# Context norm phase: squares, shift-and-round and low-part subtraction done in two halves of the channel chunks, with per-half semaphore counts

A Trainium2 kernel in raw Bass, reviewed for correctness before it was run.

## The reference

~~~python
import math
import jax
import jax.numpy as jnp
from jax import lax
import numpy as np
D_MODEL = 1024
BATCH = 1
SEQ = 2048
DEPTH = 1
GRID_W = 64
CTX_LEN = 256
N_HEADS = 8
HEAD_DIM = 64
D_ATTN = N_HEADS * HEAD_DIM
D_HYENA = 512
HYENA_ORDER = 2
FILTER_HIDDEN = 64
POS_BANDS = 16
POS_FEATS = 1 + 2 * POS_BANDS
DECAY_TARGET = 1e-2
DECAY_FAST_PCT = 0.3
DECAY_SLOW_PCT = 1.5
D_FF = 2816
CONV_WIDTH = 3
WIN_ROWS = 8
WIN_COLS = 16
ROPE_BASE = 10000.0
RMS_EPS = 1e-6
N_BRANCHES = 2
N_MOD = 6
D_IN = 3 * D_ATTN + (HYENA_ORDER + 1) * D_HYENA + N_BRANCHES * D_MODEL
kernel_name = 'hybrid_na_hyena_convffn_dit_block'
def rmsnorm(x, g):
    xf = x.astype(jnp.float32)
    y = xf * lax.rsqrt(jnp.mean(xf * xf, axis=-1, keepdims=True) + RMS_EPS)
    return (y * g.astype(jnp.float32)).astype(x.dtype)
def adaln(cvec, w, b, n_chunks):
    m = (jax.nn.silu(cvec) @ w + b)[:, None, :]
    return jnp.split(m, n_chunks, axis=-1)
def modulate(x, shift, scale):
    return x * (1 + scale) + shift
def heads(t):
    return t.reshape(t.shape[0], t.shape[1], N_HEADS, HEAD_DIM)
def split_proj(p):
    q = p[..., :D_ATTN]
    k = p[..., D_ATTN:2 * D_ATTN]
    v = p[..., 2 * D_ATTN:3 * D_ATTN]
    hy = p[..., 3 * D_ATTN:3 * D_ATTN + (HYENA_ORDER + 1) * D_HYENA]
    gl = p[..., 3 * D_ATTN + (HYENA_ORDER + 1) * D_HYENA:]
    return q, k, v, hy, gl
def dwconv(u, w, b):
    pad = CONV_WIDTH // 2
    L = u.shape[1]
    up = jnp.pad(u, ((0, 0), (pad, pad), (0, 0)))
    return sum(up[:, j:j + L] * w[j] for j in range(CONV_WIDTH)) + b
def axial_rope(t):
    L, Dh = t.shape[1], t.shape[3]
    pos = jnp.arange(L)
    row = (pos // GRID_W).astype(jnp.float32)
    col = (pos % GRID_W).astype(jnp.float32)
    n_pairs = Dh // 4
    inv_freq = ROPE_BASE ** (-jnp.arange(n_pairs, dtype=jnp.float32) / n_pairs)
    def rot(u, p):
        ang = p[:, None] * inv_freq[None, :]
        cos = jnp.cos(ang)[None, :, None, :].astype(t.dtype)
        sin = jnp.sin(ang)[None, :, None, :].astype(t.dtype)
        u1, u2 = u[..., :n_pairs], u[..., n_pairs:]
        return jnp.concatenate([u1 * cos - u2 * sin, u2 * cos + u1 * sin], axis=-1)
    half = Dh // 2
    return jnp.concatenate([rot(t[..., :half], row), rot(t[..., half:], col)], axis=-1)
def neighbourhood_attention(q_rot, k_rot, v, q_plain, k_ctx, v_ctx, rpb):
    B, S, H, Dh = q_rot.shape
    rows = S // GRID_W
    win_r = min(WIN_ROWS, rows)
    n_nb = win_r * GRID_W
    scale = Dh ** -0.5
    def grid(t):
        return t.reshape(B, rows, GRID_W, H, Dh)
    k_grid, v_grid = grid(k_rot), grid(v)
    q_rows = jnp.moveaxis(grid(q_rot), 1, 0)
    qp_rows = jnp.moveaxis(grid(q_plain), 1, 0)
    qc = jnp.arange(GRID_W)[:, None]
    kc = jnp.arange(GRID_W)[None, :]
    c_start = jnp.clip(qc - WIN_COLS // 2, 0, GRID_W - WIN_COLS)
    col_in = (kc >= c_start) & (kc < c_start + WIN_COLS)
    dc_idx = jnp.clip(kc - qc, 1 - WIN_COLS, WIN_COLS - 1) + (WIN_COLS - 1)
    band_mask = jnp.broadcast_to(col_in[:, None, :], (GRID_W, win_r, GRID_W)).reshape(GRID_W, n_nb)
    def one_row(args):
        r, q_r, qp_r = args
        r_start = jnp.clip(r - win_r // 2, 0, rows - win_r)
        kb = lax.dynamic_slice_in_dim(k_grid, r_start, win_r, axis=1).reshape(B, n_nb, H, Dh)
        vb = lax.dynamic_slice_in_dim(v_grid, r_start, win_r, axis=1).reshape(B, n_nb, H, Dh)
        dr_idx = r_start + jnp.arange(win_r) - r + (WIN_ROWS - 1)
        bias = rpb[:, dr_idx[None, :, None], dc_idx[:, None, :]].reshape(H, GRID_W, n_nb)
        s_nb = jnp.einsum('bqhd,bkhd->bhqk', q_r, kb).astype(jnp.float32) * scale + bias.astype(jnp.float32)
        s_nb = jnp.where(band_mask, s_nb, -jnp.inf)
        s_cx = jnp.einsum('bqhd,bchd->bhqc', qp_r, k_ctx).astype(jnp.float32) * scale
        probs = jax.nn.softmax(jnp.concatenate([s_nb, s_cx], axis=-1), axis=-1).astype(v.dtype)
        return (jnp.einsum('bhqk,bkhd->bqhd', probs[..., :n_nb], vb)
                + jnp.einsum('bhqc,bchd->bqhd', probs[..., n_nb:], v_ctx))
    out = lax.map(one_row, (jnp.arange(rows), q_rows, qp_rows))
    return jnp.moveaxis(out, 0, 1).reshape(B, S, H * Dh)
def context_attention(q, k, v):
    B, C, H, Dh = q.shape
    s = jnp.einsum('bqhd,bkhd->bhqk', q, k).astype(jnp.float32) * (Dh ** -0.5)
    p = jax.nn.softmax(s, axis=-1).astype(v.dtype)
    return jnp.einsum('bhqk,bkhd->bqhd', p, v).reshape(B, C, H * Dh)
def hyena_filter(L, w1, b1, w2, b2, w3, b3, sin_freq, decay):
    pos = jnp.arange(L, dtype=jnp.float32)
    t = pos / max(L - 1, 1)
    bands = jnp.linspace(1e-4, POS_BANDS - 1, POS_BANDS, dtype=jnp.float32)
    ang = (2.0 * math.pi / L) * pos[:, None] * bands[None, :]
    z = jnp.concatenate([t[:, None], jnp.cos(ang), -jnp.sin(ang)], axis=-1)
    h = jnp.sin(sin_freq[0] * (z @ w1 + b1))
    h = jnp.sin(sin_freq[1] * (h @ w2 + b2))
    h = (h @ w3 + b3).reshape(L, 2, D_HYENA)
    h = (h * jnp.exp(-t[:, None, None] * jnp.abs(decay)[None])).astype(jnp.float32)
    k_circ = jnp.concatenate([h[:, 0], jnp.zeros((1, D_HYENA), jnp.float32), h[:0:-1, 1]], axis=0)
    return k_circ / jnp.sum(jnp.abs(k_circ), axis=0, keepdims=True)
def long_conv(u, k_circ, skip):
    L = u.shape[1]
    uf = u.astype(jnp.float32)
    spec = jnp.fft.rfft(uf, n=2 * L, axis=1) * jnp.fft.rfft(k_circ, axis=0)[None]
    y = jnp.fft.irfft(spec, n=2 * L, axis=1)[:, :L]
    return (y + uf * skip.astype(jnp.float32)).astype(u.dtype)
def hyena_branch(hy, conv_w, conv_b, k_circ, skip):
    x0, x1, v = jnp.split(dwconv(hy, conv_w, conv_b), HYENA_ORDER + 1, axis=-1)
    return x0 * long_conv(x1 * v, k_circ, skip)
def merge_branches(y_na, y_hy, gate_logits, w_o_na, w_o_hy, w_out):
    g_na, g_hy = jnp.split(jax.nn.sigmoid(gate_logits), N_BRANCHES, axis=-1)
    return (g_na * (y_na @ w_o_na) + g_hy * (y_hy @ w_o_hy)) @ w_out
def conv_ffn(h, w_up, conv_w, conv_b, w_down):
    u = dwconv(h @ w_up, conv_w, conv_b)
    a, val = jnp.split(u, 2, axis=-1)
    return (jax.nn.gelu(a) * val) @ w_down
def setup_inputs(seed: int = 0) -> dict:
    key = jax.random.key(seed)
    keys = jax.random.split(key, 32)
    counter = [0]
    def nk():
        k = keys[counter[0]]
        counter[0] += 1
        return k
    def nrm(shape, scale):
        return jax.random.normal(nk(), shape, jnp.float32) * scale
    L = DEPTH
    decay_lo = -math.log(DECAY_TARGET) / DECAY_SLOW_PCT
    decay_hi = -math.log(DECAY_TARGET) / DECAY_FAST_PCT
    return {
        'x': nrm((BATCH, SEQ, D_MODEL), 1.0),
        'c': nrm((BATCH, D_MODEL), 1.0),
        'ctx': nrm((BATCH, CTX_LEN, D_MODEL), 1.0),
        'c_ctx': nrm((D_MODEL,), 1.0),
        'w_mod': nrm((L, D_MODEL, N_MOD * D_MODEL), 0.5 * D_MODEL ** -0.5),
        'b_mod': nrm((L, N_MOD * D_MODEL), 0.02),
        'norm_mix_pre': 1.0 + nrm((L, D_MODEL), 0.1),
        'norm_mix_post': 1.0 + nrm((L, D_MODEL), 0.1),
        'norm_ffn_pre': 1.0 + nrm((L, D_MODEL), 0.1),
        'norm_ffn_post': 1.0 + nrm((L, D_MODEL), 0.1),
        'w_in': nrm((L, D_MODEL, D_IN), D_MODEL ** -0.5),
        'b_in': nrm((L, D_IN), 0.02),
        'na_rpb': nrm((L, N_HEADS, 2 * WIN_ROWS - 1, 2 * WIN_COLS - 1), 0.2),
        'hy_conv_w': nrm((L, CONV_WIDTH, (HYENA_ORDER + 1) * D_HYENA), CONV_WIDTH ** -0.5),
        'hy_conv_b': nrm((L, (HYENA_ORDER + 1) * D_HYENA), 0.02),
        'hy_filt_w1': nrm((L, POS_FEATS, FILTER_HIDDEN), POS_FEATS ** -0.5),
        'hy_filt_b1': nrm((L, FILTER_HIDDEN), 0.02),
        'hy_filt_w2': nrm((L, FILTER_HIDDEN, FILTER_HIDDEN), FILTER_HIDDEN ** -0.5),
        'hy_filt_b2': nrm((L, FILTER_HIDDEN), 0.02),
        'hy_filt_w3': nrm((L, FILTER_HIDDEN, 2 * D_HYENA), FILTER_HIDDEN ** -0.5),
        'hy_filt_b3': nrm((L, 2 * D_HYENA), 0.02),
        'hy_sin_freq': 1.0 + nrm((L, 2, FILTER_HIDDEN), 0.1),
        'hy_decay': jax.random.uniform(nk(), (L, 2, D_HYENA), jnp.float32, decay_lo, decay_hi),
        'hy_skip': nrm((L, D_HYENA), 1.0),
        'w_o_na': nrm((L, D_ATTN, D_MODEL), D_ATTN ** -0.5),
        'w_o_hy': nrm((L, D_HYENA, D_MODEL), D_HYENA ** -0.5),
        'w_out': nrm((L, D_MODEL, D_MODEL), D_MODEL ** -0.5),
        'ffn_w_up': nrm((L, D_MODEL, 2 * D_FF), D_MODEL ** -0.5),
        'ffn_conv_w': nrm((L, CONV_WIDTH, 2 * D_FF), CONV_WIDTH ** -0.5),
        'ffn_conv_b': nrm((L, 2 * D_FF), 0.02),
        'ffn_w_down': nrm((L, D_FF, D_MODEL), D_FF ** -0.5),
    }
def reference(x, c, ctx, c_ctx, w_mod, b_mod, norm_mix_pre, norm_mix_post, norm_ffn_pre, norm_ffn_post,
              w_in, b_in, na_rpb, hy_conv_w, hy_conv_b, hy_filt_w1, hy_filt_b1, hy_filt_w2, hy_filt_b2,
              hy_filt_w3, hy_filt_b3, hy_sin_freq, hy_decay, hy_skip, w_o_na, w_o_hy, w_out,
              ffn_w_up, ffn_conv_w, ffn_conv_b, ffn_w_down):
    seq_lat = x.shape[1]
    seq_ctx = ctx.shape[1]
    for layer in range(DEPTH):
        update_ctx = layer + 1 < DEPTH
        w_in_l, b_in_l = w_in[layer], b_in[layer]
        filt_params = (hy_filt_w1[layer], hy_filt_b1[layer], hy_filt_w2[layer], hy_filt_b2[layer],
                       hy_filt_w3[layer], hy_filt_b3[layer], hy_sin_freq[layer], hy_decay[layer])
        out_params = (w_o_na[layer], w_o_hy[layer], w_out[layer])
        ffn_params = (ffn_w_up[layer], ffn_conv_w[layer], ffn_conv_b[layer], ffn_w_down[layer])
        sh_mix, sc_mix, g_mix, sh_ffn, sc_ffn, g_ffn = adaln(c, w_mod[layer], b_mod[layer], N_MOD)
        n_ctx_mod = N_MOD if update_ctx else 2
        ctx_mod = adaln(c_ctx[None, :], w_mod[layer][:, :n_ctx_mod * D_MODEL],
                        b_mod[layer][:n_ctx_mod * D_MODEL], n_ctx_mod)
        hc = modulate(rmsnorm(ctx, norm_mix_pre[layer]), ctx_mod[0], ctx_mod[1])
        if update_ctx:
            q_c, k_c, v_c, hy_c, gl_c = split_proj(hc @ w_in_l + b_in_l)
        else:
            k_c, v_c = jnp.split(hc @ w_in_l[:, D_ATTN:3 * D_ATTN] + b_in_l[D_ATTN:3 * D_ATTN], 2, axis=-1)
        k_c, v_c = heads(k_c), heads(v_c)
        h = modulate(rmsnorm(x, norm_mix_pre[layer]), sh_mix, sc_mix)
        q, k, v, hy, gl = split_proj(h @ w_in_l + b_in_l)
        q, k, v = heads(q), heads(k), heads(v)
        y_na = neighbourhood_attention(axial_rope(q), axial_rope(k), v, q, k_c, v_c, na_rpb[layer])
        y_hy = hyena_branch(hy, hy_conv_w[layer], hy_conv_b[layer], hyena_filter(seq_lat, *filt_params), hy_skip[layer])
        x = x + g_mix * rmsnorm(merge_branches(y_na, y_hy, gl, *out_params), norm_mix_post[layer])
        h = modulate(rmsnorm(x, norm_ffn_pre[layer]), sh_ffn, sc_ffn)
        x = x + g_ffn * rmsnorm(conv_ffn(h, *ffn_params), norm_ffn_post[layer])
        if update_ctx:
            yc_na = context_attention(heads(q_c), k_c, v_c)
            yc_hy = hyena_branch(hy_c, hy_conv_w[layer], hy_conv_b[layer], hyena_filter(seq_ctx, *filt_params), hy_skip[layer])
            ctx = ctx + ctx_mod[2] * rmsnorm(merge_branches(yc_na, yc_hy, gl_c, *out_params), norm_mix_post[layer])
            hc = modulate(rmsnorm(ctx, norm_ffn_pre[layer]), ctx_mod[3], ctx_mod[4])
            ctx = ctx + ctx_mod[5] * rmsnorm(conv_ffn(hc, *ffn_params), norm_ffn_post[layer])
    return x
_drawn_inputs = setup_inputs
def setup_inputs(seed=0):
    import zlib
    import numpy as np
    out = dict(_drawn_inputs(seed))
    spreads = {}
    factors = {'ctx': 13.873,
     'b_in': 5.269,
     'na_rpb': 8.0,
     'hy_conv_b': 5.646,
     'hy_filt_w1': 4.97,
     'hy_filt_b1': 8.0,
     'hy_filt_w2': 4.628,
     'hy_filt_b2': 8.0,
     'hy_filt_w3': 4.31,
     'hy_filt_b3': 64.0,
     'hy_sin_freq': 8.0,
     'hy_decay': 46.223,
     'ffn_conv_b': 7.394}
    for name, (base, spread) in spreads.items():
        noise = np.random.default_rng([zlib.crc32(name.encode()), seed]).standard_normal(out[name].shape)
        drawn = base * np.exp(spread * noise) if base else spread * noise
        out[name] = jnp.asarray(drawn.astype(out[name].dtype))
    for name, factor in factors.items():
        out[name] = (out[name] * factor).astype(out[name].dtype)
    return out
~~~

## The kernel before

This version passed the check below.

Parts that the change does not touch are left out, as marked.

~~~python
from contextlib import ExitStack
import concourse.bass as bass
import numpy as np
from concourse import mybir
F32 = mybir.dt.float32
F32R = mybir.dt.float32r
ALU = mybir.AluOpType
ACT = mybir.ActivationFunctionType
AX = mybir.AxisListType
ds = bass.ds
P = 128
D_MODEL, SEQ, CTX_LEN = 1024, 2048, 256
KD = D_MODEL // P
N_HEADS, HEAD_DIM, GRID_W = 8, 64, 64
ROWS = SEQ // GRID_W
D_ATTN, D_HYENA, D_FF = 512, 512, 2816
WIN_ROWS, WIN_COLS = 8, 16
KH = D_HYENA // P
FF_CHUNKS = D_FF // P
FILTER_HIDDEN, POS_BANDS = 64, 16
RMS_EPS = 1e-6
MASKED = -1e30
BANK = 512
Q0, K0, V0, HY0, GATE0, IN_CHUNKS = 0, 4, 8, 12, 24, 40
X00 = HY0 + 2 * KH
MOD_CHUNKS = 48
SH_MIX, SC_MIX, G_MIX, SH_FFN, SC_FFN, G_FFN = (KD * i for i in range(6))
NFFT = 2 * SEQ
R = 64
HEAD_ORDER = np.arange(HEAD_DIM).reshape(2, 2, 16).transpose(1, 0, 2).reshape(-1)
VEC = {}
# ... lines 32 to 37 left out
N_VEC = _at
# ... lines 39 to 41 left out
def scope(nc, ctx, tag):
    sems = []
    def sb(name, shape, dt=F32):
        return ctx.enter_context(nc.sbuf_tensor(f"{tag}_{name}", shape, dt))
    def ps(name, shape):
        return ctx.enter_context(nc.psum_tensor(f"{tag}_{name}", shape, F32))
    def sem(name):
        s = ctx.enter_context(nc.semaphore(f"{tag}_{name}"))
# ... lines 50 to 92 left out
def filter_phase(nc, core):
# ... lines 94 to 99 left out
    with ExitStack() as ctx:
# ... lines 101 to 142 left out
        MOD_ROUNDS = MOD_CHUNKS * P // (2 * BANK)
# ... lines 144 to 257 left out
        def _(act):
            def modulation(start, end):
                with act.Fori(start, end) as i:
                    for g in range(2):
                        act.wait_ge(mod_mm, 2 * i + g + 1)
                        nc.scalar.activation(mod_row[:, ds((2 * BANK) * i + BANK * g, BANK)], ps_s[0:2, g, :], ACT.Copy).then_inc(mod_out, 1)
            act.sem_inc(spec_out, 2)
            act.sem_inc(mod_out, 2)
# ... lines 266 to 275 left out
            with act.Fori(0, tiles) as i:
                for s in range(2):
                    act.wait_ge(kc_ready, 2 * i + s + 1)
                    nc.scalar.activation(dec[:, s, :], decay[:, :], ACT.Exp,
                                         scale=neg_t[:, ds(i + tiles * s, 1)]).then_inc(dec_ready, 1)
                for s in range(2):
                    act.wait_ge(kc_ready, 2 * i + s + 3)
# ... lines 283 to 285 left out
                    act.wait_ge(stored[s], 16 * i + 16)
                    nc.scalar.activation(spec[:, s, :], ps_s[:, s, :], ACT.Copy).then_inc(spec_out, 1)
        @block.vector
        def _(dve):
            done = [0]
            def chain(ins):
                ins.then_inc(wrap, 1)
                done[0] += 1
                dve.wait_ge(wrap, done[0])
            dve.sem_inc(kc_ready, 2)
            dve.wait_ge(const_in, 16 * n_const)
            for n in range(2):
                dve.wait_ge(mm_layer, n + 1)
                chain(nc.vector.tensor_scalar(h2[:, :], ps_h[:, :], hid[:, 2 * n:2 * n + 1], hid[:, 2 * n + 1:2 * n + 2], ALU.add, ALU.mult))
                chain(nc.vector.tensor_scalar(turns[:, :], h2[:, :], float(1 / (2 * np.pi)), magic, ALU.mult, ALU.add))
                chain(nc.vector.tensor_scalar(turns[:, :], turns[:, :], -magic, None, ALU.add))
                chain(nc.vector.scalar_tensor_tensor(h2[:, :], turns[:, :], -two_pi_1, h2[:, :], ALU.mult, ALU.add))
                chain(nc.vector.scalar_tensor_tensor(h2[:, :], turns[:, :], -two_pi_2, h2[:, :], ALU.mult, ALU.add))
                chain(nc.vector.scalar_tensor_tensor(h2[:, :], turns[:, :], -two_pi_3, h2[:, :], ALU.mult, ALU.add))
                chain(nc.vector.tensor_scalar(turns[:, :], h2[:, :], pi_below, -pi_below, ALU.min, ALU.max))
            rs_on_dve(nc, core, dve, ps_n, ms_done, eps_added, rooted, rs_done)
            dve.wait_ge(layer, 2)
            with dve.Fori(0, tiles) as i:
                for s in range(2):
                    nc.vector.tensor_copy(hs[64 * s:64 * s + 64, s, :], h2[64 * s:64 * s + 64, ds(P * i, P)]).then_inc(hs_ready, 1)
                for s in range(2):
                    dve.wait_ge(tile_mm, 2 * i + s + 1)
                    dve.wait_ge(spec_out, 2 * i + s + 1)
                    nc.vector.tensor_tensor(kc[:, s, :], ps_h[:, ds(BANK * s, BANK)], b3[:, :], ALU.add).then_inc(kc_step, 1)
                    dve.wait_ge(kc_step, 2 * i + s + 1)
                    dve.wait_ge(dec_ready, 2 * i + s + 1)
                    nc.vector.scalar_tensor_tensor(kc[:, s, :], kc[:, s, :], keep[:, ds(i + tiles * s, 1)], dec[:, s, :],
                                                   ALU.mult, ALU.mult).then_inc(kc_ready, 1)
            dve.wait_ge(norm_mm, 1)
            nc.vector.reciprocal(core.rnorm[:, :], ps_n[:, 0:KH]).then_inc(norm_done, 1)
            dve.wait_ge(norm_done, 1)
            dve.wait_ge(mod_flip, 1)
            nc.vector.tensor_tensor(core.mod[:, :, :], ps_m[:, :, :],
                                    core.vec[:, VEC["b_mod"]:VEC["b_mod"] + MOD_CHUNKS].unsqueeze(2).broadcast_to((P, MOD_CHUNKS, 2)), ALU.add
                                    ).then_inc(mod_done, 1)
            dve.wait_ge(mod_done, 1)
        block_ctx.close()
        clear(nc, sems)
def context_norm_phase(nc, core, act_hi, act_lo):
    W = CTX_LEN
    with ExitStack() as ctx:
        sb, ps, sem, sems = scope(nc, ctx, "norm_ctx")
        x, sq = sb("x", [P, KD, W]), sb("sq", [P, KD, W])
        rs = sb("rs", [P, W])
        col = sb("col", [P, 3, KD])
        ms = ps("ms", [P, BANK])
        x_in, cols, squared, ms_done, eps_added, rooted, rs_done, scaled, shifted, hi_done, lo_done = (sem(n) for n in (
            "x_in", "cols", "squared", "ms_done", "eps_added", "rooted", "rs_done", "scaled", "shifted", "hi_done", "lo_done"))
        block_ctx = ExitStack()
        block = block_ctx.enter_context(nc.Block())
        @block.sync
        def _(sp):
            sp.dma_start(x[:, :, :], core.d["ctx"].rearrange("k p t -> p k t")).then_inc(x_in, 16)
        @block.tensor
        def _(pe):
            pe.wait_ge(squared, 1)
            for k in range(KD):
                last = nc.tensor.matmul(ms[:, 0:W], core.mean[:, :], sq[:, k, :], start=(k == 0), stop=(k == KD - 1))
            last.then_inc(ms_done, 1)
        @block.scalar
        def _(act):
            act.wait_ge(x_in, 16)
            nc.scalar.activation(sq[:, :, :], x[:, :, :], ACT.Square).then_inc(squared, 1)
            act.wait_ge(eps_added, 1)
            nc.scalar.activation(rs[:, :], rs[:, :], ACT.Sqrt).then_inc(rooted, 1)
            act.wait_ge(cols, 3)
            act.wait_ge(scaled, 1)
            for k in range(KD):
                last = nc.scalar.activation(x[:, k, :], x[:, k, :], ACT.Identity, bias=col[:, 1, k:k + 1], scale=col[:, 0, k:k + 1])
            last.then_inc(shifted, 1)
            act.wait_ge(shifted, 1)
            nc.scalar.activation(act_hi[:, :, :], x[:, :, :], ACT.Copy).then_inc(hi_done, 1)
        @block.vector
        def _(dve):
            nc.vector.tensor_scalar(col[:, 2, :], core.mod[:, SC_MIX:SC_MIX + KD, 1], 1.0, None, ALU.add).then_inc(cols, 1)
            dve.wait_ge(cols, 1)
            nc.vector.tensor_tensor(col[:, 0, :], col[:, 2, :], core.vec[:, VEC["mix_pre"]:VEC["mix_pre"] + KD], ALU.mult).then_inc(cols, 1)
            nc.vector.tensor_copy(col[:, 1, :], core.mod[:, SH_MIX:SH_MIX + KD, 1]).then_inc(cols, 1)
            dve.wait_ge(ms_done, 1)
            nc.vector.tensor_scalar(rs[:, :], ms[:, 0:W], RMS_EPS, None, ALU.add).then_inc(eps_added, 1)
            dve.wait_ge(rooted, 1)
            nc.vector.reciprocal(rs[:, :], rs[:, :]).then_inc(rs_done, 1)
            dve.wait_ge(rs_done, 1)
            nc.vector.tensor_tensor(x[:, :, :], x[:, :, :], rs[:, :].unsqueeze(1).broadcast_to((P, KD, W)), ALU.mult).then_inc(scaled, 1)
            dve.wait_ge(hi_done, 1)
            nc.vector.tensor_tensor(act_lo[:, :, :], x[:, :, :], act_hi[:, :, :].bitcast(F32), ALU.subtract).then_inc(lo_done, 1)
            dve.wait_ge(lo_done, 1)
        block_ctx.close()
        clear(nc, sems)
def residual_phase(nc, core, x1):
    d = core.d
    NB = 3
    with ExitStack() as ctx:
        sb, ps, sem, sems = scope(nc, ctx, "res")
        x, r = sb("x", [P, NB, SEQ]), sb("r", [P, NB, SEQ])
        sq = sb("sq", [P, 2, SEQ])
        total = sb("total", [P, SEQ])
        gain = sb("gain", [P, KD])
        rs_all = ps("rs_all", [P, SEQ])
        ms = ps("ms", [P, BANK])
        x_in = [sem(f"x_in{b}") for b in range(NB)]
        spread, gained, scaled, x1_done, squared, summed, ms_done, eps_added, rooted, rs_done = (sem(n) for n in (
            "spread", "gained", "scaled", "x1_done", "squared", "summed", "ms_done", "eps_added", "rooted", "rs_done"))
        block_ctx = ExitStack()
        block = block_ctx.enter_context(nc.Block())
        @block.sync
        def _(sp):
            for k in range(KD):
                if k >= NB:
                    sp.wait_ge(x1_done, k - NB + 1)
                sp.dma_start(r[:, k % NB, :], d["branch"][k]).then_inc(x_in[k % NB], 16)
                sp.dma_start(x[:, k % NB, :], d["x"][k]).then_inc(x_in[k % NB], 16)
        @block.tensor
        def _(pe):
            spread_rs(nc, core, rs_all).then_inc(spread, 1)
            pe.wait_ge(summed, KD)
            fold_mean_square(nc, core, ms, total).then_inc(ms_done, 1)
        @block.scalar
        def _(act):
            for k in range(KD):
                act.wait_ge(x1_done, k + 1)
                if k >= 2:
                    act.wait_ge(summed, k - 1)
                nc.scalar.activation(total[:, :] if k == 0 else sq[:, k % 2, :], x1[:, k, :], ACT.Square).then_inc(squared, 1)
            root_on_act(nc, core, act, eps_added, rooted)
        @block.gpsimd
        def _(pool):
            pool.wait_ge(squared, 1)
            pool.sem_inc(summed, 1)
            for k in range(1, KD):
                pool.wait_ge(squared, k + 1)
                pool.wait_ge(summed, k)
                nc.gpsimd.tensor_tensor(total[:, :], total[:, :], sq[:, k % 2, :], ALU.add).then_inc(summed, 1)
        @block.vector
        def _(dve):
# ... lines 426 to 438 left out
def product(nc, out, w_hi, w_lo, x_hi, x_lo, first, last):
    nc.tensor.matmul(out, w_hi, x_hi, start=first, stop=False)
    nc.tensor.matmul(out, w_hi, x_lo, start=False, stop=False)
    return nc.tensor.matmul(out, w_lo, x_hi, start=False, stop=last)
def weight_splitter(nc, pool, i, b, count0, zero, w_in, w_raw, w_hi, w_lo, hi_done, w_ready, mm_done):
    pool.wait_ge(w_in[b], 16 * i + 16)
    pool.wait_ge(mm_done, 2 * i + b + 1 + count0)
    nc.gpsimd.tensor_tensor(w_hi[:, b, :, :], w_raw[:, b, :, :], zero, ALU.add).then_inc(hi_done, 1)
    pool.wait_ge(hi_done, 2 * i + b + 1)
    nc.gpsimd.tensor_tensor(w_lo[:, b, :, :], w_raw[:, b, :, :], w_hi[:, b, :, :].bitcast(F32), ALU.subtract).then_inc(w_ready, 1)
def projection_phase(nc, core, tag, w_d, segments, act_hi, act_lo, tokens, rotary=None, norm=None):
    vec = core.vec
# ... lines 451 to 455 left out
    rounds = total_chunks // 2
    conv_like = [n for n, kind in enumerate(kinds) if kind in ("gated", "conv")]
    conv_start = starts[conv_like[0]] if conv_like else None
    with ExitStack() as ctx:
# ... lines 460 to 470 left out
        if rotary:
            HALF = tokens // 2
            cos, sin = sb("cos", [P, 2, HALF]), sb("sin", [P, 2, HALF])
            qk, partner = sb("qk", [P, HALF]), sb("partner", [P, HALF])
            ROT_LOADS = 1 + 4
# ... lines 476 to 478 left out
        stored = [sem(f"stored{b}") for b in range(n_out)]
        zeroed, q_scaled, hi_done, w_ready, mm_done, evac = (sem(n) for n in ("zeroed", "q_scaled", "hi_done", "w_ready", "mm_done", "evac"))
        act_out, conv_step, conv_done, gelu_done, pair_done = (sem(n) for n in ("act_out", "conv_step", "conv_done", "gelu_done", "pair_done"))
        if norm:
            x_d, norm_w, shift, scale, x_save = norm
            scratch = [out[:, 0, :]] + ([work[:, 0, :], work[:, 1, :]] if per_pair else [out[:, 1, :], work[:, 0, :]])
            NS = len(scratch)
            col = sb("col", [P, 3, KD])
            x_in = [sem(f"x_in{n}") for n in range(NS)]
            x_saved = [sem(f"x_saved{k}") for k in range(KD)] if x_save is not None else []
            cols, spread, scaled, shifted, act_hi_done, act_lo_done = (
                sem(n) for n in ("cols", "spread", "scaled", "shifted", "act_hi_done", "act_lo_done"))
        block_ctx = ExitStack()
        block = block_ctx.enter_context(nc.Block())
        @block.sync
        def _(sp):
# ... lines 495 to 506 left out
            def rot_load(i, b):
                sp.wait_ge(rot_stored, 32 * i + (16 * b + 16))
                at = slice(HALF * b, HALF * (b + 1))
                sp.dma_start(qk[:, :], rotary[1][ds(i, 1), :, at].rearrange("a p t -> (a p) t")).then_inc(rot_in, 16)
                for blk in range(4):
# ... lines 512 to 521 left out
            def chunk(start, kind, out_d, i, b, source):
# ... lines 523 to 547 left out
                if rotate:
                    rot_store(i, b)
            for n, (kind, first, count, out_d, _bias) in enumerate(segments):
                if rotary and kind == "sigmoid":
                    for b in range(2):
# ... lines 553 to 565 left out
        def _(pool):
# ... lines 567 to 569 left out
            with pool.Fori(0, plain_rounds) as i:
                for b in range(2):
                    weight_splitter(nc, pool, i, b, 0, zeros, w_in, w_raw, w_hi, w_lo, hi_done, w_ready, mm_done)
            if rotary:
                pool.wait_ge(rot_const, 32)
                tt = nc.gpsimd.tensor_tensor
                def split(i, b):
                    weight_splitter(nc, pool, i + plain_rounds, b, 0, zeros, w_in, w_raw, w_hi, w_lo, hi_done, w_ready, mm_done)
                def rotate(u, b):
                    pool.wait_ge(rot_in, (16 * ROT_LOADS) * u + 16 * ROT_LOADS)
# ... lines 580 to 594 left out
        def _(pe):
            def chunk(i, b):
                pe.wait_ge(w_ready, 2 * i + b + 1)
                pe.wait_ge(evac, 2 * i + b + 1)
                for g in range(tokens // bank):
                    at = slice(bank * g, bank * (g + 1))
                    for k in range(KD):
                        last = product(nc, acc[:, b, at], w_hi[:, b, k, :], w_lo[:, b, k, :],
# ... lines 603 to 621 left out
        def _(act):
            if not per_pair:
                act.sem_inc(evac, 2)
            if norm:
                act.wait_ge(cols, 3)
                for k in range(KD):
                    t = scratch[k % NS]
                    act.wait_ge(scaled, k + 1)
                    nc.scalar.activation(t, t, ACT.Identity, bias=col[:, 1, k:k + 1], scale=col[:, 0, k:k + 1]).then_inc(shifted, 1)
                    act.wait_ge(shifted, k + 1)
                    nc.scalar.activation(act_hi[:, k, :], t, ACT.Copy).then_inc(act_hi_done, 1)
            if "query" in kinds:
                act.wait_ge(q_scaled, 1)
            for n, (kind, first, count, out_d, bias) in enumerate(segments):
                with act.Fori(0, count // 2) as i:
                    for b in range(2):
# ... lines 638 to 641 left out
                        if kind in ("bias", "sigmoid"):
                            nc.scalar.activation(out[:, b, :], acc[:, b, 0:tokens], ACT.Sigmoid if kind == "sigmoid" else ACT.Identity,
                                                 bias=vec[:, ds(m + bias, 1)]).then_inc(evac, 1)
                        elif kind == "query":
                            nc.scalar.activation(out[:, b, :], acc[:, b, 0:tokens], ACT.Identity, bias=q_bias[:, ds(m, 1)],
                                                 scale=HEAD_DIM ** -0.5).then_inc(evac, 1)
                        elif kind in ("gated", "conv"):
                            act.wait_ge(conv_done, m + (starts[n] - conv_start + 1))
                            nc.scalar.activation(work[:, 0, :], acc[:, b, :], ACT.Identity, bias=vec[:, ds(m + bias, 1)]).then_inc(evac, 1)
                        else:
                            act.wait_ge(conv_done, i + 1)
                            nc.scalar.activation(work[:, b, :], acc[:, b, :], ACT.Identity, bias=vec[:, ds(m + VEC["ff_b"], 1)],
                                                 scale=vec[:, ds(m + VEC["ff_w1"], 1)]).then_inc(act_out, 1)
                            if b == 0:
                                act.wait_ge(evac, m + 3)
                                nc.scalar.activation(work[:, 0, :], work[:, 0, :], ACT.Gelu_apprx_tanh).then_inc(gelu_done, 1)
        @block.vector
        def _(dve):
            if norm:
                nc.vector.tensor_scalar(col[:, 2, :], core.mod[:, scale:scale + KD, 0], 1.0, None, ALU.add).then_inc(cols, 1)
                dve.wait_ge(cols, 1)
                nc.vector.tensor_tensor(col[:, 0, :], col[:, 2, :], vec[:, norm_w:norm_w + KD], ALU.mult).then_inc(cols, 1)
                nc.vector.tensor_copy(col[:, 1, :], core.mod[:, shift:shift + KD, 0]).then_inc(cols, 1)
                def scale_chunk(k):
                    t = scratch[k % NS]
# ... lines 667 to 674 left out
                for k in range(KD):
# ... lines 676 to 680 left out
                    if x_save is not None:
                        dve.wait_ge(scaled, k + 1)
                        dve.wait_ge(x_saved[k], 16)
                    nc.vector.tensor_tensor(act_lo[:, k, :], scratch[k % NS], act_hi[:, k, :].bitcast(F32), ALU.subtract).then_inc(act_lo_done, 1)
            if "query" in kinds:
                bias = segments[kinds.index("query")][4]
                nc.vector.tensor_scalar(q_bias[:, :], vec[:, bias:bias + KH], HEAD_DIM ** -0.5, None, ALU.mult).then_inc(q_scaled, 1)
            if conv_like:
                dve.sem_inc(conv_done, 1)
# ... lines 690 to 727 left out
def attention_phase(nc, core):
    d = core.d
    PAIRS = ROWS // 2
    BLOCKS = PAIRS // 2
    NB = (WIN_ROWS + 1) * GRID_W
    EDGE = WIN_ROWS * GRID_W
    CX = CTX_LEN
    CXT = CX // P
    TAB = 14 * GRID_W
    TILES = SEQ // P
    E_BUFS = 4
    UNITS = 2 * PAIRS
# ... lines 740 to 752 left out
    with ExitStack() as ctx:
# ... lines 754 to 784 left out
        LOADS = 4 * 2 + 1
        V_GROUPS = -(-(TILES + CXT) // 4)
        STEPS_P = 7
# ... lines 788 to 818 left out
        def _(pool):
# ... lines 820 to 835 left out
            def prepare(j, hb):
# ... lines 837 to 842 left out
                pool.wait_ge(step, base + 5)
                tt(kx_ll[:, hb, :], kx[:, :], kx_hh[:, hb, :].bitcast(F32), ALU.subtract).then_inc(step, 1)
                tt(k_ll[:, hb, :], k[:, :], k_hh[:, hb, :].bitcast(F32), ALU.subtract).then_inc(step, 1)
                pool.wait_ge(step, base + 7)
                tt(q_plain[low, hb, :], q[low, :], q_plain[low, hb, :].bitcast(F32), ALU.subtract)
                tt(q_rot[low, hb, :], qr[low, :], q_rot[low, hb, :].bitcast(F32), ALU.subtract).then_inc(prepared, 1)
                pool.wait_ge(prepared, head(j, hb) + 1)
                pool.sem_inc(raw_used, 1)
# ... lines 851 to 853 left out
            pool.wait_ge(step, 2)
            tt(kx_ll[:, 0, :], kx[:, :], kx_hh[:, 0, :].bitcast(F32), ALU.subtract).then_inc(prepared, 1)
            pool.wait_ge(prepared, 1)
            pool.wait_ge(first_lo, 3)
# ... lines 858 to 946 left out
        def _(act):
            def hi(j, u, bank):
# ... lines 949 to 952 left out
                act.wait_ge((flip_a, flip_b)[bank], UNITS * j + u + 1)
                nc.scalar.activation(dest(pt_hi, m, a, nk, bank), source(nk, a, bank), ACT.Copy).then_inc((hi_a, hi_b)[bank], 1)
            def exps(j, u):
                nk, _, col = window(u % PAIRS)
                st, ee, b = stat[:, u % E_BUFS, :], e[:, u % E_BUFS, :], u % 2
                act.wait_ge(neg_max, UNITS * j + u + 1)
                if col is None:
                    nc.scalar.activation(ee[:, 0:CX + nk], ee[:, 0:CX + nk], ACT.Exp, bias=st[:, 2:3], accum_out=st[:, 5:6]).then_inc(exp_done, 1)
                else:
                    nc.scalar.activation(ee[:, 0:CX], s_ps[:, b, 0:CX], ACT.Exp, bias=st[:, 2:3], accum_out=st[:, 3:4])
                    nc.scalar.activation(ee[:, CX:CX + nk], ee[:, CX:CX + nk], ACT.Exp, bias=st[:, 2:3], accum_out=st[:, 4:5]).then_inc(exp_done, 1)
            act.sem_inc(head_done, 2)
            for b in range(2):
                act.sem_inc(stored[b], 16)
            act.wait_ge(loaded, 16 * LOADS)
            for hi_part, raw in ((q_plain, q), (q_rot, qr), (k_hh, k)):
                nc.scalar.activation(hi_part[:, 0, :], raw[:, :], ACT.Copy).then_inc(first_hi, 1)
            with act.Fori(0, N_HEADS // 2) as j:
                for g, first, n in tile_groups():
                    act.wait_ge(v_flip, V_GROUPS * j + g + 2)
                    act_in = v_bank(g)[:, 0:P * n].rearrange("p (t h c) -> p t h c", h=2, c=HEAD_DIM)
                    nc.scalar.activation(vt[:, first:first + n, :, 0, :], act_in, ACT.Copy).then_inc(v_hi, 1)
                for t in range(UNITS + 4):
                    if 2 <= t < UNITS + 2:
# ... lines 977 to 982 left out
                    if t >= 4 and t % 2 == 0:
                        act.wait_ge(pv, (2 * BLOCKS) * j + (t - 4) // 2 + 1)
                        nc.scalar.activation(o_sb[:, :], o_ps[:, 0:2 * P], ACT.Copy).then_inc(o_out, 1)
                    if t >= 5 and t % 2:
                        m = (t - 5) // 2
                        act.wait_ge(y_mm, (2 * BLOCKS) * j + m + 1)
                        act.wait_ge(stored[m % 2], (16 * BLOCKS) * j + 16 * (m // 2) + 16)
                        nc.scalar.activation(y[:, m % 2, :], y_ps[0:HEAD_DIM, 0:2 * P], ACT.Copy).then_inc(y_out, 1)
                        act.wait_ge(y_out, (2 * BLOCKS) * j + m + 1)
                        hb, at = 64 * (m // BLOCKS), 2 * P * (m % BLOCKS)
# ... lines 993 to 995 left out
        def _(dve):
# ... lines 997 to 1036 left out
            for n, (lo_part, hi_part, raw, rows) in enumerate(((q_plain, q_plain, q, low), (q_rot, q_rot, qr, low), (k_ll, k_hh, k, slice(0, P)))):
                dve.wait_ge(first_hi, n + 1)
                nc.vector.tensor_tensor(lo_part[rows, 0, :], raw[rows, :], hi_part[rows, 0, :].bitcast(F32), ALU.subtract).then_inc(first_lo, 1)
            dve.wait_ge(zeroed, 7)
            with dve.Fori(0, N_HEADS // 2) as j:
                for g, first, n in tile_groups():
                    dve.wait_ge(v_hi, V_GROUPS * j + g + 1)
                    nc.vector.tensor_tensor(vt[:, first:first + n, :, 1, :], v_bank(g)[:, 0:P * n].rearrange("p (t h c) -> p t h c", h=2, c=HEAD_DIM),
                                            vt[:, first:first + n, :, 0, :].bitcast(F32), ALU.subtract).then_inc(v_lo, 1)
                for t in range(UNITS + 2):
                    if t % PAIRS == 0 and t < UNITS:
# ... lines 1048 to 1064 left out
def hyena_phase(nc, core):
    d = core.d
    with ExitStack() as ctx:
# ... lines 1068 to 1078 left out
        with ExitStack() as inner_ctx:
            ps1 = inner_ctx.enter_context(nc.psum_tensor("hy_flip_ps", [P, 2, BANK], F32))
            ps2 = inner_ctx.enter_context(nc.psum_tensor("hy_s1_ps", [P, 2, 2, BANK], F32))
            block_ctx = ExitStack()
            block = block_ctx.enter_context(nc.Block())
            TILES = R // 4
# ... lines 1085 to 1131 left out
            def _(act):
                with act.Fori(0, TILES // 2) as i:
                    for b in range(2):
                        act.wait_ge(flip, 2 * i + b + 3)
                        nc.scalar.activation(ut[:, b, :], ps1[:, b, :], ACT.Copy).then_inc(ut_ready, 1)
                    for b in range(2):
                        act.wait_ge(s1_mm, 2 * i + b + 1)
                        act.wait_ge(s1_stored[b], 32 * i + 16)
                        nc.scalar.activation(spec[:, b, :, :], ps2[:, b, :, :], ACT.Copy).then_inc(s1_out, 1)
            block_ctx.close()
        G = R // 2
        NB = 4
        ROUNDS = G // NB
        with ExitStack() as inner_ctx:
            isb = lambda n, s: inner_ctx.enter_context(nc.sbuf_tensor(f"hy_{n}", s, F32))
# ... lines 1147 to 1152 left out
            psg = inner_ctx.enter_context(nc.psum_tensor("hy_g_ps", [P, 2, 4, BANK], F32))
# ... lines 1154 to 1158 left out
            FWD_LOADS = 5
# ... lines 1160 to 1198 left out
            def _(act):
                def copy_k(i, b):
                    act.wait_ge(fwd_k, NB * i + b + 1)
                    nc.scalar.activation(ka[:, b % 2, :], psg[:, b % 2, 2, :], ACT.Copy)
                    nc.scalar.activation(kb[:, b % 2, :], psg[:, b % 2, 3, :], ACT.Copy).then_inc(k_out, 1)
                def store(i, b):
                    g = NB * i + b
                    act.wait_ge(inv, g + NB + 1)
                    act.wait_ge(b_stored[b % 2], (16 * NB) * i + 32 * (b // 2) + 16)
                    nc.scalar.activation(bo[:, b % 2, :], psg[:, b % 2, 0, :], ACT.Copy).then_inc(b_out, 1)
                    act.wait_ge(b_out, g + 3)
                    for c in range(2):
# ... lines 1211 to 1235 left out
        with ExitStack() as inner_ctx:
            TG = R // 16
            bt = inner_ctx.enter_context(nc.sbuf_tensor("hy_bt", [P, TG, 8, D_HYENA], F32))
            x0 = inner_ctx.enter_context(nc.sbuf_tensor("hy_x0", [P, KH, SEQ], F32))
            psy = inner_ctx.enter_context(nc.psum_tensor("hy_y_ps", [P, 2, KH, BANK], F32))
# ... lines 1241 to 1284 left out
def merge_phase(nc, core):
    d = core.d
    HALF = SEQ // 2
    ROUNDS = KD // 2
    with ExitStack() as ctx:
# ... lines 1290 to 1399 left out
        def _(act):
            def split(h, i, b):
                act.wait_ge(raw_in[b], (8 * KD) * h + 16 * i + 16)
                nc.scalar.activation(act_hi[:, ds(2 * i + b, 1), :].rearrange("p a t -> p (a t)"), raw[:, b, :], ACT.Copy).then_inc(split_hi, 1)
            for b in range(2):
                act.sem_inc(stored[b], 16)
# ... lines 1406 to 1408 left out
            for h in range(2):
                with act.Fori(0, ROUNDS) as i:
                    for b in range(2):
                        act.wait_ge(merged, 2 * i + b + (KD * h + 1))
                        nc.scalar.activation(mix_hi[:, ds(2 * i + b, 1), :].rearrange("p a t -> p (a t)"), out[:, b, :], ACT.Copy).then_inc(mix_hi_done, 1)
                with act.Fori(0, ROUNDS) as i:
                    for b in range(2):
                        n = 2 * i + b
                        act.wait_ge(mm_done, n + (2 * KD * h + KD + 3))
                        act.wait_ge(squared, n + (KD * h + 1))
                        act.wait_ge(stored[b], 16 * i + (8 * KD * h + 16))
                        nc.scalar.activation(out[:, b, :], acc[:, b, 0, :], ACT.Copy).then_inc(evac, 1)
                        act.wait_ge(evac, n + (KD * h + 1))
                        act.dma_start(d["branch"][ds(n, 1), :, HALF * h:HALF * (h + 1)].rearrange("a p t -> (a p) t"), out[:, b, :]
# ... lines 1423 to 1429 left out
        def _(dve):
            def split(h, i, b):
                at = ds(2 * i + b, 1)
                dve.wait_ge(split_hi, KD * h + 2 * i + b + 1)
                nc.vector.tensor_tensor(act_lo[:, at, :].rearrange("p a t -> p (a t)"), raw[:, b, :],
                                        act_hi[:, at, :].rearrange("p a t -> p (a t)").bitcast(F32), ALU.subtract).then_inc(split_lo, 1)
            nc.vector.memset(total[:, :], 0.0).then_inc(summed, 1)
            dve.sem_inc(squared, 2)
# ... lines 1438 to 1440 left out
            for h in range(2):
# ... lines 1442 to 1444 left out
                with dve.Fori(0, ROUNDS) as i:
                    for b in range(2):
# ... lines 1447 to 1453 left out
                        nc.vector.tensor_tensor(mix_lo[:, at, :].rearrange("p a t -> p (a t)"), out[:, b, :],
                                                mix_hi[:, at, :].rearrange("p a t -> p (a t)").bitcast(F32), ALU.subtract).then_inc(mix_lo_done, 1)
                dve.wait_ge(mix_lo_done, KD * h + KD)
                with dve.Fori(0, ROUNDS) as i:
                    for b in range(2):
                        n, part = 2 * i + b, total[:, HALF * h:HALF * (h + 1)]
                        dve.wait_ge(summed, n + (KD * h + 1))
                        dve.wait_ge(evac, n + (KD * h + 1))
                        nc.vector.tensor_tensor(sq[:, :], out[:, b, :], out[:, b, :], ALU.mult).then_inc(squared, 1)
                        dve.wait_ge(squared, n + (KD * h + 3))
                        nc.vector.tensor_tensor(part, part, sq[:, :], ALU.add).then_inc(summed, 1)
                        if h == 0:
                            split(1, i, b)
# ... lines 1467 to 1469 left out
def down_phase(nc, core):
    d = core.d
    with ExitStack() as ctx:
# ... lines 1473 to 1492 left out
        GROUPS = SEQ // BANK
# ... lines 1494 to 1496 left out
        FIRST = 4
# ... lines 1498 to 1550 left out
        def _(pool):
            with pool.Fori(0, GROUPS) as t:
                for n in range(1, KD):
                    pool.wait_ge(squared, KD * t + n + 3)
                    if n > 1:
                        pool.wait_ge(summed, (KD - 1) * t + n - 1)
# ... lines 1557 to 1590 left out
        def _(act):
            def hidden_hi(t, k):
                act.wait_ge(g_in[k % 2], (16 * (FF_CHUNKS // 2)) * t + 16 * (k // 2 + 1))
                act.wait_ge(mm_done, FF_CHUNKS * t + k + 1)
                nc.scalar.activation(g_hi[:, k % 2, :], g_raw[:, k % 2, :], ACT.Copy).then_inc(g_hi_done, 1)
            def results(t, to_dram=True):
                for n in range(KD):
                    act.wait_ge(out_mm, KD * t + n + 1)
                    act.wait_ge(squared, KD * t + n + 1)
                    if to_dram or n < 2:
                        act.wait_ge(stored[n % 2], (16 * (KD // 2)) * t + 16 * (n // 2 + 1))
                    nc.scalar.activation(out[:, n % 2, :], acc[:, n, :], ACT.Copy).then_inc(evac, 1)
                    if not to_dram:
                        continue
# ... lines 1605 to 1613 left out
            for k in range(FF_CHUNKS):
                act.wait_ge(w_in[k % 2], 16 * (k // 2 + 1))
                nc.scalar.activation(w_hi[:, k, :], raw[:, k % 2, :], ACT.Copy).then_inc(w_hi_done, 1)
                hidden_hi(0, k)
            with act.Fori(1, GROUPS) as t:
# ... lines 1619 to 1627 left out
        def _(dve):
            def hidden_lo(t, k):
                dve.wait_ge(g_hi_done, FF_CHUNKS * t + k + 1)
                nc.vector.tensor_tensor(g_lo[:, k % 2, :], g_raw[:, k % 2, :], g_hi[:, k % 2, :].bitcast(F32), ALU.subtract).then_inc(g_ready, 1)
            def squares(t):
                dve.wait_ge(final, KD * t)
                for n in range(KD):
# ... lines 1635 to 1637 left out
                    nc.vector.tensor_tensor(r_raw[:, n % 2, :] if n else total[:, :], out[:, n % 2, :], out[:, n % 2, :], ALU.mult
                                            ).then_inc(squared, 1)
            def inverse_rms(t):
                dve.wait_ge(ms_done, t)
# ... lines 1642 to 1657 left out
            for k in range(FF_CHUNKS):
                dve.wait_ge(w_hi_done, k + 1)
                nc.vector.tensor_tensor(w_lo[:, k, :], raw[:, k % 2, :], w_hi[:, k, :].bitcast(F32), ALU.subtract).then_inc(w_lo_done, 1)
                hidden_lo(0, k)
            dve.wait_ge(w_lo_done, FF_CHUNKS)
# ... lines 1663 to 1684 left out
def layer_program(nc, d):
    core = Core(nc, d)
    for name, shape in (("proj", (IN_CHUNKS, P, SEQ)), ("ctx_kv", (2 * KH, P, CTX_LEN)), ("rotated", (V0, P, SEQ)), ("branches", (KD, P, SEQ)),
                        ("branch", (KD, P, SEQ)), ("x1", (KD, P, SEQ)), ("hidden", (FF_CHUNKS, P, SEQ)),
                        ("spec_k", (R, R, D_HYENA)), ("spec_u", (R, R, D_HYENA)), ("spec_y", (R, R, D_HYENA))):
        d[name] = nc.dram_tensor(f"scratch_{name}", shape, F32).ap()
    with ExitStack() as ctx:
        core.vec = ctx.enter_context(nc.sbuf_tensor("vec", [P, N_VEC], F32))
        core.mod = ctx.enter_context(nc.sbuf_tensor("mod", [P, MOD_CHUNKS, 2], F32))
        core.mean = ctx.enter_context(nc.sbuf_tensor("mean", [P, P], F32))
        core.rnorm = ctx.enter_context(nc.sbuf_tensor("rnorm", [P, KH], F32))
        before_down = ctx.enter_context(ExitStack())
        core.pick = before_down.enter_context(nc.sbuf_tensor("pick", [P, SEQ // BANK, P], F32))
        core.rs = before_down.enter_context(nc.sbuf_tensor("rs", [P, BANK], F32))
        core.ident = before_down.enter_context(nc.sbuf_tensor("ident", [P, P], F32))
        setup_phase(nc, core)
        filter_phase(nc, core)
        def operand(stack, tag, tokens):
            return (stack.enter_context(nc.sbuf_tensor(f"{tag}_hi", [P, KD, tokens], F32R)),
                    stack.enter_context(nc.sbuf_tensor(f"{tag}_lo", [P, KD, tokens], F32R)))
# ... lines 1705 to 1718 left out
        with nc.sbuf_tensor("x1", [P, KD, SEQ], F32) as x1:
            residual_phase(nc, core, x1)
        with ExitStack() as s:
            lo = s.enter_context(nc.sbuf_tensor("ffn_act_lo", [P, KD, SEQ], F32R))
            hi = s.enter_context(nc.sbuf_tensor("ffn_act_hi", [P, KD, SEQ], F32R))
# ... lines 1724 to 1786 left out
def shape_constants():
# ... lines 1788 to 1790 left out
    c["fold"] = np.tile(np.eye(HEAD_DIM, dtype=f), (2, 1))
# ... lines 1792 to 1823 left out
    for i, ch in enumerate(np.tile(HEAD_ORDER, 2)):
# ... lines 1825 to 1831 left out
    c["colmask"] = np.tile(mask, (2, 1))
# ... lines 1833 to 1879 left out
def kernel(**inputs):
# ... lines 1881 to 1884 left out
    d = {n: nc.dram_tensor(f"in_{n}", a.shape, mybir.dt.from_np(a.dtype), kind="ExternalInput").ap() for n, a in arrays.items()}
    d["out"] = nc.dram_tensor("out", (KD, P, SEQ), F32, kind="ExternalOutput").ap()
# ... lines 1887 to 1890 left out
~~~

## The change

The context norm phase worked on all eight channel chunks at once, so the TensorEngine waited for the whole square and the VectorEngine waited for the whole high part. The change cuts the work into chunks 0–3 and 4–7. The mean-square matmuls can begin on the first half while ScalarE squares the second. VectorE can subtract the first half's low part while ScalarE shifts and rounds the second.

~~~diff
--- before.py
+++ after.py
@@ -327,8 +327,9 @@
         block_ctx.close()
         clear(nc, sems)
 def context_norm_phase(nc, core, act_hi, act_lo):
     W = CTX_LEN
+    HALVES = slice(0, KD // 2), slice(KD // 2, KD)
     with ExitStack() as ctx:
         sb, ps, sem, sems = scope(nc, ctx, "norm_ctx")
         x, sq = sb("x", [P, KD, W]), sb("sq", [P, KD, W])
         rs = sb("rs", [P, W])
@@ -342,25 +343,27 @@
         def _(sp):
             sp.dma_start(x[:, :, :], core.d["ctx"].rearrange("k p t -> p k t")).then_inc(x_in, 16)
         @block.tensor
         def _(pe):
-            pe.wait_ge(squared, 1)
             for k in range(KD):
+                pe.wait_ge(squared, 1 + k // (KD // 2))
                 last = nc.tensor.matmul(ms[:, 0:W], core.mean[:, :], sq[:, k, :], start=(k == 0), stop=(k == KD - 1))
             last.then_inc(ms_done, 1)
         @block.scalar
         def _(act):
             act.wait_ge(x_in, 16)
-            nc.scalar.activation(sq[:, :, :], x[:, :, :], ACT.Square).then_inc(squared, 1)
+            for part in HALVES:
+                nc.scalar.activation(sq[:, part, :], x[:, part, :], ACT.Square).then_inc(squared, 1)
             act.wait_ge(eps_added, 1)
             nc.scalar.activation(rs[:, :], rs[:, :], ACT.Sqrt).then_inc(rooted, 1)
             act.wait_ge(cols, 3)
             act.wait_ge(scaled, 1)
-            for k in range(KD):
-                last = nc.scalar.activation(x[:, k, :], x[:, k, :], ACT.Identity, bias=col[:, 1, k:k + 1], scale=col[:, 0, k:k + 1])
-            last.then_inc(shifted, 1)
-            act.wait_ge(shifted, 1)
-            nc.scalar.activation(act_hi[:, :, :], x[:, :, :], ACT.Copy).then_inc(hi_done, 1)
+            for h, part in enumerate(HALVES):
+                for k in range(part.start, part.stop):
+                    last = nc.scalar.activation(x[:, k, :], x[:, k, :], ACT.Identity, bias=col[:, 1, k:k + 1], scale=col[:, 0, k:k + 1])
+                last.then_inc(shifted, 1)
+                act.wait_ge(shifted, h + 1)
+                nc.scalar.activation(act_hi[:, part, :], x[:, part, :], ACT.Copy).then_inc(hi_done, 1)
         @block.vector
         def _(dve):
             nc.vector.tensor_scalar(col[:, 2, :], core.mod[:, SC_MIX:SC_MIX + KD, 1], 1.0, None, ALU.add).then_inc(cols, 1)
             dve.wait_ge(cols, 1)
@@ -371,11 +374,12 @@
             dve.wait_ge(rooted, 1)
             nc.vector.reciprocal(rs[:, :], rs[:, :]).then_inc(rs_done, 1)
             dve.wait_ge(rs_done, 1)
             nc.vector.tensor_tensor(x[:, :, :], x[:, :, :], rs[:, :].unsqueeze(1).broadcast_to((P, KD, W)), ALU.mult).then_inc(scaled, 1)
-            dve.wait_ge(hi_done, 1)
-            nc.vector.tensor_tensor(act_lo[:, :, :], x[:, :, :], act_hi[:, :, :].bitcast(F32), ALU.subtract).then_inc(lo_done, 1)
-            dve.wait_ge(lo_done, 1)
+            for h, part in enumerate(HALVES):
+                dve.wait_ge(hi_done, h + 1)
+                nc.vector.tensor_tensor(act_lo[:, part, :], x[:, part, :], act_hi[:, part, :].bitcast(F32), ALU.subtract).then_inc(lo_done, 1)
+            dve.wait_ge(lo_done, 2)
         block_ctx.close()
         clear(nc, sems)
 def residual_phase(nc, core, x1):
     d = core.d
~~~

## The check

The check is the build for the chip, then a run in the instruction-level simulator with its race detector on. The run must end, and the outputs must be finite and agree with the reference within bounds. The ways it can end:

A. it passes
B. a data race: two accesses to the same memory (SBUF, PSUM or DRAM) that nothing orders, a PSUM bank conflict among them
C. a semaphore race: a wait that different increments can meet, or an increment or clear that is not ordered with a wait and can change what the wait sees
D. deadlock or hang: instructions wait on each other for ever, whether the build finds the cycle, the simulator stops, or the run times out
E. NaN or inf turns up in an output or on the way
F. wrong values: finite, but they differ from the reference by more than the check allows
G. a read of memory that was never written or still holds another tile's data, or an access out of bounds
H. the build refuses the kernel: no space, an operand or instruction that the hardware rules do not allow, or a check of the builder such as low-precision accumulation
I. the chip stops the program with an error

## The review, before the run

`KD` is 8, so `HALVES` is `slice(0, 4)` and `slice(4, 8)`. The two slices are disjoint and cover every chunk.

**x, the buffer now shared while in flight (least trusted place).** VectorE reads `x[:, part, :]` for its subtraction while ScalarE may still be writing other chunks in place.
- For h=0, VectorE reads chunks 0–3. ScalarE at that time writes `x[:, k, :]` for k = 4–7, then reads `x[:, 4:8, :]` for its copy.
- Per partition these are elements 0–1023 against 1024–2047, so no byte is shared.
- VectorE's reads of half h come after ScalarE's writes. The four Identity activations end in `last.then_inc(shifted, 1)`. The Copy sits behind `act.wait_ge(shifted, h + 1)` and raises `hi_done`. VectorE waits with `dve.wait_ge(hi_done, h + 1)`.
- Only the last Identity of a half carries the increment. The previous version relied on the same in-order completion over eight activations, so four are covered too.
- Both ScalarE halves come after VectorE's in-place scaling through the single `act.wait_ge(scaled, 1)`, because that scaling still covers all of `x`.

**sq and ms.** ScalarE writes `sq[:, part, :]` and raises `squared` once per half.
- TensorE waits for `1 + k // (KD // 2)`, which is 1 for k = 0–3 and 2 for k = 4–7. Each matmul therefore reads only a finished half.
- The second square can run beside matmuls 0–3, on disjoint elements of `sq`.
- ScalarE's squares only read `x`. VectorE first overwrites `x` after `ms_done`, the square root and `rs_done`. That chain passes through the k = 7 matmul and hence `squared` = 2.
- The waits inside the accumulation group do no harm. `start` is set only at k = 0, `stop` only at k = 7, and no other matmul of this phase touches the bank. VectorE reads `ms` only after `ms_done`, so there is no PSUM collision.

**Counts, each from a cleared semaphore, no runtime loops.**
- `squared`: 2 increments, highest wait 2.
- `shifted`: 2 increments, waits 1 and 2.
- `hi_done`: 2 increments, waits 1 and 2.
- `lo_done`: 2 increments, final wait raised to 2.
- `scaled`, `rooted`, `eps_added`, `rs_done` and `ms_done`: one increment each, each waited for. `cols` still reaches 3 and `x_in` still reaches 16.

Every increment is covered by a wait before the block closes, so `clear(nc, sems)` has none outstanding.

**Semaphore ordering.** Each changed semaphore has one producing engine, and its increments come in program order. Two unwaited increments in a row on one engine, met by rising waits elsewhere, already occur in the passing version: `first_hi` on ScalarE is waited for with `n + 1` on VectorE. No wait can be met by the wrong increment.

**Deadlock.** ScalarE's second half waits on nothing from VectorE's subtraction. VectorE's first subtraction needs only ScalarE's first half. TensorE needs only the squares, which need only `x_in`. There is no cycle.

**act_hi and act_lo.** ScalarE writes each half of `act_hi` once before VectorE reads it. VectorE writes disjoint halves of `act_lo`. Both are complete at `dve.wait_ge(lo_done, 2)`, before the projection can use them.

**Operands and build.** `[P, 4, 256]` slices keep the contiguous layout of the old whole-tensor operands. `act_hi[:, part, :].bitcast(F32)` is the same bitcast on a sub-range, and sliced bitcasts are used elsewhere. Both VectorE inputs start at partition 0. No allocation is added.

**Numerics.** Per-element arithmetic and the matmul accumulation order are unchanged. The result should match the earlier version exactly, so wrong values or NaN have no source here.

Chances: A 96%, B 1.5%, C 1%, D 0.4%, E 0.1%, F 0.4%, G 0.2%, H 0.3%, I 0.1%.
Forecast: A.

## The result

The version passed the check.

## Which parts matter

Each of these was run through the same check:

- the change without its part at lines 346 to 348 (from `pe.wait_ge(squared, 1)`) of the kernel before: failed with a data race ("RaceCondition: Single-core race (core 0) / READ(norm_ctx_sq) without proper synchronization with prior op WRITE(norm_ctx_sq) which is Activation instruction #115, but this READ is only synchronized with Activation instructions through #114. / Prior Instruction I-771 : ACT Activation out=[dt.float32@norm_ctx_sq_set+1024:[[2048, 128], [1, 1024]]] in=[dt.float32@norm_ctx_x_set+1024:[[2048, 128], [1, 1024]], 0, 1, 0] func=ActivationFunctionType.Square  update:S[norm_ctx_squared]++1")
- the change without its part at lines 358 to 362 (from `for k in range(KD):`) of the kernel before: deadlocked ("DeadlockException: Deadlock detected! / simulate(): machine quiescent with 6 timeline(s) still parked — deadlock: /   core 0 I-808: parked on SemWait { wait: SyncWait { sync_type: semaphore, id: 147, ant_name: Some("norm_ctx_hi_done"), wait_mode: sem_ge_imm, wait_value: Some(2), wait_reg: None }, receive_overhead_ns: 7 }")
- the change without its part at lines 375 to 377 (from `dve.wait_ge(hi_done, 1)`) of the kernel before: failed with a data race ("RaceCondition: Single-core race (core 0) / READ(norm_ctx_x) without proper synchronization with prior op WRITE(norm_ctx_x) which is Activation instruction #122, but this READ is only synchronized with Activation instructions through #121. / Prior Instruction I-789 : ACT Activation out=[dt.float32@norm_ctx_x_set+1024:[[2048, 128], [1, 256]]] in=[dt.float32@norm_ctx_x_set+1024:[[2048, 128], [1, 256]], dt.float32@norm_ctx_col_set+12:[[24, 128], [1, 1]], dt.float32@norm_ctx_col_set+4:[[24, 128], [1, 1]], 0] func=ActivationFunctionType.Identity ")

## Why

**What the check showed.** The whole change passed. Three runs with one part left out all failed, so none of those three parts could stay as it was beside the rest of the change.

**sq between ScalarE and TensorE.** ScalarE squares `sq[:, part, :]` twice, and `squared` rises once after each. TensorE asks for `pe.wait_ge(squared, 1 + k // (KD // 2))`, which is 1 for k = 0–3 and 2 for k = 4–7.

With the old single `pe.wait_ge(squared, 1)` kept, the run reported a race on `norm_ctx_sq`. The prior write was Activation #115, at offset +1024 with 1024 elements per partition: chunks 4–7, the second square. TensorE was ordered only through #114, the first square. The old wait value was still met, but it now meant half of the data.

**x between ScalarE and VectorE.** While VectorE subtracts chunks 0–3, ScalarE may be rewriting chunks 4–7 of `x` in place. Two things keep this safe.
- Both sides use the same slices in `HALVES`, elements 0–1023 and 1024–2047 of each partition.
- The chain within a half is `last.then_inc(shifted, 1)`, then `act.wait_ge(shifted, h + 1)`, then the Copy that raises `hi_done`, then `dve.wait_ge(hi_done, h + 1)`.

With VectorE's old whole-tensor subtraction kept, the run reported a race on `norm_ctx_x`. It can be counted out from #114 and #115 as the squares: #116 is the Sqrt, #117–#120 are the Identities for k = 0–3, #121 is the first Copy, and #122 is the Identity for k = 4. The message names #122, at offset +1024 with 256 elements, and says the read was ordered only through #121. Again one increment had come to stand for half the tensor, while the reader took all of it.

By reading, the same whole-tensor subtraction could also read the second half of `act_hi` before its Copy, since nothing orders the two. The run stopped at `x`, so that is not run.

**hi_done counts.** The two Copies raise `hi_done` to 2, and VectorE waits for 1 and then 2.

With ScalarE's old code kept, its stream for this block ends with one Copy and one increment. VectorE passes `dve.wait_ge(hi_done, 1)`, subtracts the first half, and then stops at the second wait. The message shows a wait for `norm_ctx_hi_done` with value 2, a value that only VectorE's loop asks for. No engine holds back a pending increment; the second one does not exist.

**Places with no left-out run.**
- The split of the Square: by count, a single square would leave `squared` at 1, and TensorE would wait at k = 4 for ever. Not run.
- `dve.wait_ge(lo_done, 2)`: it holds VectorE until both halves of `act_lo` are written. A value of 1 would leave the second half unwaited before the block closes and `clear(nc, sems)` follows. Not run on its own.
- ScalarE's squares read `x`, and VectorE later scales `x` in place. That scaling waits behind `ms_done`, which follows the k = 7 matmul and therefore both squares.
- Accumulation: `start=(k == 0)` and `stop=(k == KD - 1)` are unchanged, so the wait at k = 4 only pauses the group. VectorE reads `ms` after `ms_done`.

**Numerics.** The arithmetic per element and the order of the eight matmuls are the same as in the version that passed.

**Not settled.** No timing is shown, so whether the overlap saves time is open. The deadlock message reports six parked timelines and prints one, so the other five are not identified here.

## On a chip

`last.then_inc(shifted, 1)` sits on the fourth of four ScalarE activations and stands for all four. The Trainium skill's page "PSUM — Partial Sum Buffer" says that ScalarE's queue is strict FIFO and that an engine-attached increment fires when its instruction completes, but does not say that the earlier activations' writes to SBUF have landed by then. The previous version leaned on the same pattern over eight activations; no run on a chip is shown for either.

## The review in hindsight

The forecast was right. The deciding step was the treatment of `x`, named as the least trusted place: "For h=0, VectorE reads chunks 0–3. ScalarE at that time writes `x[:, k, :]` for k = 4–7", followed by "elements 0–1023 against 1024–2047, so no byte is shared". The left-out run of VectorE's part raced on exactly that boundary, at offset +1024.

The mapping "1 for k = 0–3 and 2 for k = 4–7" for `squared` and the count "`hi_done`: 2 increments, waits 1 and 2" are likewise the two places where the other left-out runs failed. No real flaw shows in the review.

## What to carry to other kernels

When one instruction is split into parts that each raise the same semaphore, every reader's wait changes meaning: the old value now stands for the first part only. Move the producer, the wait values and the consumer's slices together. Here a consumer left whole behind the old wait raced, so did a reader whose slices were already per chunk but whose wait stayed at 1, and a producer left whole deadlocked. For a buffer rewritten in place during the overlap, work out the element ranges of both engines and see that they use the same cut.
